# A change to a kernel

A Trainium2 kernel in raw Bass. Each change is traced through the code before it is run; then its result is given, and at the end why.

## The inputs

From the reference program:

~~~python
D_MODEL = 1024
BATCH = 1
SEQ = 512
DEPTH = 2
N_MIXERS = 2
NORM_EPS = 1e-6
MLA_HEADS = 8
MLA_Q_LORA = 384
MLA_KV_LORA = 256
MLA_NOPE = 128
MLA_ROPE = 64
MLA_V = 128
ROPE_THETA = 10000.0
ATTN_QBLOCK = 128
HG_HEADS = 8
HG_DK = D_MODEL // HG_HEADS
HG_DV = D_MODEL // HG_HEADS
HG_CHUNK = 64
PEER_HEADS = 8
PEER_NKEYS = 128
PEER_EXPERTS = PEER_NKEYS * PEER_NKEYS
PEER_QDIM = 256
PEER_HALF = PEER_QDIM // 2
PEER_TOPK = 16
PEER_TBLOCK = 128
kernel_name = 'hybrid_mla_hgrn2_peer'
_drawn_inputs = setup_inputs
def setup_inputs(seed: int = 0) -> dict:
    key = jax.random.key(seed)
    ks = jax.random.split(key, 20)
    n_a = (DEPTH + N_MIXERS - 1) // N_MIXERS
    n_b = DEPTH // N_MIXERS
    F = HG_HEADS * HG_DK
    E = HG_HEADS * HG_DV
    def nrm(k, shape, scale):
        return jax.random.normal(k, shape, jnp.float32) * scale
    def gain(k, shape):
        return 1.0 + 0.02 * jax.random.normal(k, shape, jnp.float32)
    return {
        'x': nrm(ks[0], (BATCH, SEQ, D_MODEL), 1.0),
        'positions': jnp.broadcast_to(jnp.arange(SEQ, dtype=jnp.int32), (BATCH, SEQ)),
        'ln_mix': gain(ks[1], (DEPTH, D_MODEL)),
        'ln_ffn': gain(ks[2], (DEPTH, D_MODEL)),
        'ln_final': gain(ks[3], (D_MODEL,)),
        'mla_w_in': nrm(ks[4], (n_a, D_MODEL, MLA_Q_LORA + MLA_KV_LORA + MLA_ROPE), D_MODEL ** -0.5),
        'mla_q_norm': gain(ks[5], (n_a, MLA_Q_LORA)),
        'mla_w_q_up': nrm(ks[6], (n_a, MLA_Q_LORA, MLA_HEADS * (MLA_NOPE + MLA_ROPE)), MLA_Q_LORA ** -0.5),
        'mla_kv_norm': gain(ks[7], (n_a, MLA_KV_LORA)),
        'mla_w_kv_up': nrm(ks[8], (n_a, MLA_KV_LORA, MLA_HEADS * (MLA_NOPE + MLA_V)), MLA_KV_LORA ** -0.5),
        'mla_w_out': nrm(ks[9], (n_a, MLA_HEADS * MLA_V, D_MODEL), (MLA_HEADS * MLA_V) ** -0.5),
        'hg_w_in': nrm(ks[10], (n_b, D_MODEL, 2 * F + 2 * E), D_MODEL ** -0.5),
        'hg_lb': nrm(ks[11], (DEPTH, F), 0.5),
        'hg_out_norm': gain(ks[12], (n_b, E)),
        'hg_w_out': nrm(ks[13], (n_b, E, D_MODEL), E ** -0.5),
        'peer_w_q': nrm(ks[14], (DEPTH, D_MODEL, PEER_HEADS * PEER_QDIM), D_MODEL ** -0.5),
        'peer_sub_keys': nrm(ks[15], (DEPTH, PEER_HEADS, 2, PEER_NKEYS, PEER_HALF), PEER_HALF ** -0.5),
        'peer_u': nrm(ks[16], (DEPTH, PEER_EXPERTS, D_MODEL), D_MODEL ** -0.5),
        'peer_v': nrm(ks[17], (DEPTH, PEER_EXPERTS, D_MODEL), (PEER_HEADS * PEER_TOPK) ** -0.5),
    }
def setup_inputs(seed=0):
    import zlib
    import numpy as np
    out = dict(_drawn_inputs(seed))
    spreads = {}
    factors = {'ln_mix': 3.158,
     'ln_ffn': 41.147,
     'ln_final': 9.027,
     'mla_q_norm': 8.0,
     'mla_kv_norm': 8.0,
     'hg_out_norm': 18.052}
    for name, (base, spread) in spreads.items():
        noise = np.random.default_rng([zlib.crc32(name.encode()), seed]).standard_normal(out[name].shape)
        drawn = base * np.exp(spread * noise) if base else spread * noise
        out[name] = __import__('jax').numpy.asarray(drawn.astype(out[name].dtype))
    for name, factor in factors.items():
        out[name] = (out[name] * factor).astype(out[name].dtype)
    return out
~~~

## The kernel

This version passes the check below. Parts that the changes do not touch are left out, as marked.

~~~python
from contextlib import ExitStack
import numpy as np
import concourse.bass as bass
from concourse import mybir
ALU = mybir.AluOpType
ACT = mybir.ActivationFunctionType
AX = mybir.AxisListType
F32 = mybir.dt.float32
F32R = mybir.dt.float32r
BF16 = mybir.dt.bfloat16
F16 = mybir.dt.float16
I32 = mybir.dt.int32
U32 = mybir.dt.uint32
P = 128
SEQ, DM = 512, 1024
TT = SEQ // P
KC = DM // P
HEADS = 8
EPS = 1e-6
Q_LORA, KV_LORA, NOPE, ROPE = 384, 256, 128, 64
QC, VC = Q_LORA // P, KV_LORA // P
ATT_SCALE = float(NOPE + ROPE) ** -0.5
THETA = 10000.0
NKEYS, TOPK = 128, 16
HK = HEADS * TOPK
LEVELS = 7
LOWEST = -3.0e38
# ... lines 28 to 33 left out
RING = 4
# ... lines 35 to 46 left out
BASE, N_TILES = {}, 0
for _name, _n in STREAM:
    BASE[_name] = N_TILES
# ... lines 50 to 60 left out
class Banks:
    def __init__(self):
        self.bank, self.before, self.ready, self.frees = {}, {}, {}, {}
        self.signals = 0
        self.count = {"act": 0, "dve": 0, "exp": 0, "state": 0, "kd": 0, "sum": 0}
        self.turn, self.last = {}, {}
    def add(self, key, frees, tile=None, banks=tuple(range(8))):
        n = self.turn.get(banks, 0)
        self.turn[banks] = n + 1
        bank = self.bank[key] = banks[n % len(banks)]
        self.before[key] = self.last.get(bank)
        self.last[bank] = key
        if tile is None:
            self.signals += 1
            self.ready[key] = ("ps_ready", self.signals)
        else:
            self.ready[key] = ("tile_used", tile + 1)
        self.count[frees] += 1
        self.frees[key] = (frees, self.count[frees])
# ... lines 80 to 95 left out
def plan():
    b = Banks()
    def norm(k):
        for c in range(KC):
            b.add(("xT", k, c), "dve")
    def eight(name, last_tile, frees):
        for n in range(8):
# ... lines 103 to 111 stand in the diff
    for m in range(8):
        end = 2 * m + 1
        b.add(("k_up", m), "act", BASE["k_up"] + end // 8 if end % 8 == 7 else None)
    eight("v_up", BASE["v_up"] + VC - 1, "act")
    for n in range(4 * HEADS + 2):
        if n < 4 * HEADS:
            b.add(("s", n), "exp", None, (0, 1, 2))
        if n >= 2:
            b.add(("pT", n - 2), "act", None, (3, 4, 5))
            if n % 4 == 1:
                b.add(("o", (n - 2) // 4), "dve", None, (6, 7))
# ... lines 123 to 149 left out
def model(nc, x, pos, consts, masks, gains, fgain, mla_t, hg_t, pq_t, keys_t, u_t, v_t, out):
    jobs = plan()
    ctx = ExitStack()
    with ctx:
# ... lines 154 to 156 left out
        def sem(name):
            if name not in sems:
                sems[name] = ctx.enter_context(nc.semaphore(name))
            return sems[name]
# ... lines 161 to 168 left out
        resid = sb("resid", [P, TT, DM])
# ... lines 170 to 173 left out
        stat = sb("stat", [P, 16])
# ... lines 175 to 184 left out
        def cut(offset, *shape):
            n = int(np.prod(shape))
            ap = arena[:, offset:offset + n]
            if len(shape) == 1:
                return ap
            names = "abcd"[:len(shape)]
            return ap.rearrange(f"p ({' '.join(names)}) -> p {' '.join(names)}", **dict(zip(names, shape)))
        zT = cut(0, 7, SEQ)
        cosT, sinT = cut(3584, SEQ), cut(4096, SEQ)
        tmp = cut(4608, 4, SEQ)
        qn, kn = cut(6656, HEADS, SEQ), cut(10752, HEADS, SEQ)
        qr, kr = cut(14848, 4, SEQ), cut(16896, SEQ)
# ... lines 197 to 203 stand in the diff
        gate_ld = cut(4096, 2, SEQ, GF)
        scores = cut(4096, TT, 16, NKEYS)
        val = cut(12288, 16, TOPK)
        ixu = cut(12544, 16, TOPK).bitcast(U32)
# ... lines 208 to 231 left out
        lbt = cut(R0 + 5504, 4, KC)
        final_gain = cut(0, DM)
        final = cut(1024, TT, DM)
        ps_ready, tile_used = sem("ps_ready"), sem("tile_used")
# ... lines 236 to 241 stand in the diff
        gate_loaded = [sem(f"gate_loaded{n}") for n in range(2)]
        gelu_done = sem("gelu_done")
        gate_moved = sem("gate_moved")
        gates_made = sem("gates_made")
        onehots = sem("onehots")
        def PSb(key):
            return PS[:, jobs.bank[key], :]
        def ready(eng, key):
            name, count = jobs.ready[key]
            eng.wait_ge(sem(name), count)
        def free(ins, key):
            return ins.then_inc(freed[jobs.frees[key][0]], 1)
        def was_freed(eng, key):
            frees, count = jobs.frees[key]
            eng.wait_ge(freed[frees], count)
        blocks = {
            "z": mla_t, "pq0": pq_t[0], "u0": u_t[0], "v0": v_t[0], "hg_q": hg_t, "pq1": pq_t[1],
            "u1": u_t[1], "v1": v_t[1],
# ... lines 260 to 262 left out
        def _(sp):
            def load_tile(n, src, slot):
                if not isinstance(n, int) or n >= RING:
                    sp.wait_ge(lo_ready, n - (RING - 1))
                sp.dma_start(w_raw[:, slot, :], src).then_inc(landed[slot], 16)
            def load_range(name, count, first=0):
# ... lines 269 to 280 stand in the diff
                was_freed(sp, ("mla_out", 7) if layer == 0 else ("hg_out", 7))
                sp.dma_start(keysT, keys_t[layer]).then_inc(sem("keys_in"), 16)
                load_range(f"pq{layer}", 16)
                def store_act(c, j):
                    sp.wait_ge(gelu_done, c + (NKEYS * layer + 4 + 1))
                    sp.dma_start(acts_dram[bass.ds(c, 1)].rearrange("a p n -> (a p) n"),
                                 act_st[:, j, :]).then_inc(act_stored[j], 16)
                def store_gates(turn, b):
                    groups = HALF_TOK // 4
                    sp.wait_ge(gate_moved, turn * (2 * groups) + (b + 1) * groups + SEQ // 4 * layer + 2)
                    sp.dma_start(
# ... lines 292 to 322 left out
                for j in range(H_SLOTS):
                    sp.wait_ge(act_stored[j], 16 * TURNS * (layer + 1))
                for b in range(2):
                    sp.wait_ge(gate_stored[b], 16 * (TURNS - ROUTED_TURN) * (layer + 1))
                def v_turn(i, first):
                    for j in range(UNROLL):
                        if not (first and j < RING):
                            load_v(i * UNROLL + j, j)
                        if j % GF == 0:
                            b = j // GF
                            if not first:
                                sp.wait_ge(sem("product_made"), i * UNROLL + (j - GF + NKEYS * layer))
# ... lines 335 to 337 left out
                        if not first:
                            sp.wait_ge(sem("product_made"), i * UNROLL + (j - UNROLL + 1 + NKEYS * layer))
# ... lines 340 to 347 left out
            sp.wait_ge(sem("final_free"), 1)
            sp.dma_start(final_gain, fgain.partition_broadcast(P)).then_inc(sem("fgain_in"), 16)
            for t in range(TT):
                sp.wait_ge(sem("final_made"), t + 1)
                sp.dma_start(out[t * P:(t + 1) * P, :], final[:, t, :]).then_inc(sem("out_done"), 16)
            sp.wait_ge(sem("out_done"), 16 * TT)
        @block.gpsimd
        def _(pool):
            def low(n, slot):
                pool.wait_ge(hi_ready, n + 1)
                pool.tensor_tensor(w_lo[:, slot, :], w_raw[:, slot, :], f32(w_hi[:, slot, :]),
                                   ALU.subtract).then_inc(lo_ready, 1)
# ... lines 360 to 365 left out
        def _(act):
            step = [0]
            def chain(ins):
                step[0] += 1
                ins.then_inc(sem("act_step"), 1)
                act.wait_ge(sem("act_step"), step[0])
            def high(n, slot, lap):
                act.wait_ge(landed[slot], lap * 16 + 16)
                if not isinstance(n, int) or n >= RING:
                    act.wait_ge(tile_used, n - (RING - 1))
                act.activation(w_hi[:, slot, :], w_raw[:, slot, :], ACT.Copy).then_inc(hi_ready, 1)
            def next_high(n):
# ... lines 378 to 417 stand in the diff
            for m in range(16):
                if m < 8:
                    ready(act, ("q_up", m))
                    free(act.activation(qn[:, m, :], PSb(("q_up", m)), ACT.Copy), ("q_up", m))
                for b in range(3 * m, 3 * m + 3):
                    if b % 8 == 7:
                        next_high(BASE["q_up"] + b // 8)
            for m in range(8):
                ready(act, ("k_up", m))
# ... lines 427 to 435 left out
            def exponent(n):
                w = (n % 4 + 1) * P
                act.wait_ge(sem("bias"), n + 1)
                free(act.activation(prob[:, n % 2, 0:w], PSb(("s", n))[:, 0:w], ACT.Exp,
                                    bias=stat[:, 12 + n % 2:13 + n % 2], scale=ATT_SCALE,
                                    accum_out=stat[:, 14 + n % 2:15 + n % 2]), ("s", n))
            for n in range(2):
                exponent(n)
            for n in range(4 * HEADS):
                h, qt = n // 4, n % 4
                ready(act, ("pT", n))
                if qt == 0 and h >= 2:
                    ready(act, ("o", h - 2))
                free(act.activation(pT[:, h % 2, 0:qt + 1, qt * P:(qt + 1) * P],
                                    PSb(("pT", n))[:, 0:(qt + 1) * P].rearrange("p (j q) -> p j q", q=P),
                                    ACT.Copy), ("pT", n))
                if n + 2 < 4 * HEADS:
                    exponent(n + 2)
                if n >= 6 and (n - 6) % 4 == 0 or n == 4 * HEADS - 1:
                    for hh in ([(n - 6) // 4] if n < 4 * HEADS - 1 else [HEADS - 1]):
                        ready(act, ("o", hh))
                        act.activation(x_hi[:, hh, :], PSb(("o", hh)), ACT.Copy).then_inc(sem("o_high"), 1)
            for n in range(8):
                next_high(BASE["mla_out"] + n)
            def experts(layer):
                bu, bv, bq = BASE[f"u{layer}"], BASE[f"v{layer}"], BASE[f"pq{layer}"]
                if layer == 0:
                    act.sem_inc(gelu_done, 4)
                    act.sem_inc(gate_moved, 2)
                norm(2 * layer + 1)
                for n in range(16):
                    ready(act, (f"pq{layer}", n))
                    if n >= 2:
                        ready(act, (f"sc{layer}", n - 2))
                    free(act.activation(qT[:, n % 2, :], PSb((f"pq{layer}", n)), ACT.Copy),
                         (f"pq{layer}", n))
                    next_high(bq + n)
# ... lines 473 to 480 left out
                def move_gates(turn, q):
# ... lines 482 to 485 left out
                    act.activation(
                        gate_st[:, b].rearrange("p g t f -> p t g f")[:, 4 * k:4 * k + 4],
                        PS[:, 4 + q % 2, :].rearrange("p (t g f) -> p t g f", t=4, f=GF),
                        ACT.Copy, scale=1.0 / GATE_UNIT).then_inc(gate_moved, 1)
# ... lines 490 to 504 left out
                def product_high(c, j):
                    act.wait_ge(sem("product_made"), c + (NKEYS * layer + 1))
# ... lines 507 to 512 left out
                def v_turn(i, n):
                    for j in range(n):
                        high(i * UNROLL + (bv + j + RING), (bv + j) % RING,
                             i * (UNROLL // RING) + (bv + j + RING) // RING)
                        product_high(i * UNROLL + (j + RING), j)
                with act.Fori(0, TURNS - 1) as i:
                    v_turn(i, UNROLL)
                v_turn(TURNS - 1, RING)
                for c in range(NKEYS - RING, NKEYS):
                    next_high(bv + c)
            experts(0)
            norm(2)
            for n in range(8):
                ready(act, ("hg_q", n))
                free(act.activation(gq[:, n, :], PSb(("hg_q", n)), ACT.Silu), ("hg_q", n))
                next_high(BASE["hg_q"] + n)
            for n in range(8):
                ready(act, ("hg_f", n))
                ins = free(act.activation(gb[:, n, :], PSb(("hg_f", n)), ACT.Sigmoid), ("hg_f", n))
                next_high(BASE["hg_f"] + n)
            for n in range(8):
                ready(act, ("hg_g", n))
                free(act.activation(gg_[:, n, :], PSb(("hg_g", n)), ACT.Silu), ("hg_g", n))
                next_high(BASE["hg_g"] + n)
# ... lines 537 to 552 left out
            for h in range(HEADS):
# ... lines 554 to 558 left out
                for k in range(8):
# ... lines 560 to 568 left out
                    if k == 2:
                        ready(act, ("kd", h))
# ... lines 571 to 574 left out
            head_out(HEADS - 1)
            for h in range(HEADS):
                was_freed(act, ("hss", h))
                act.activation(gk[:, h, :], gk[:, h, :], ACT.Sqrt).then_inc(sem("head_root"), 1)
            for h in range(HEADS):
                act.wait_ge(sem("gated"), h + 1)
                act.activation(x_hi[:, h, :], gq[:, h, :], ACT.Copy).then_inc(sem("gated_high"), 1)
            for n in range(8):
                next_high(BASE["hg_out"] + n)
            experts(1)
            rstd_of_resid(4)
        @block.vector
        def _(dve):
            step = [0]
            def chain(ins):
                step[0] += 1
                ins.then_inc(sem("dve_step"), 1)
# ... lines 592 to 594 left out
            def mean_square(k, t):
                dve.wait_ge(sem("squares"), TT * k + t + 1)
                dve.tensor_scalar(stat[:, 4 + t:5 + t], stat[:, t:t + 1], 1.0 / DM, EPS, ALU.mult, ALU.add)\
                   .then_inc(sem("mean"), 1)
# ... lines 599 to 630 stand in the diff
            chain(dve.tensor_scalar(angle, turns, const[:, C_INV:C_INV + 1], None, ALU.mult))
            for n in range(2):
                r = tmp[:, n, :]
                chain(dve.tensor_scalar(turns, angle, INV_2PI, 0.25 * n, ALU.mult, ALU.add))
                chain(dve.tensor_scalar(turns, turns, ROUNDER, None, ALU.add))
                chain(dve.tensor_scalar(turns, turns, ROUNDER, None, ALU.subtract))
                chain(dve.scalar_tensor_tensor(r, turns, -TWO_PI[0], angle, ALU.mult, ALU.add))
                chain(dve.scalar_tensor_tensor(r, turns, -TWO_PI[1], r, ALU.mult, ALU.add))
                chain(dve.scalar_tensor_tensor(r, turns, -TWO_PI[2], r, ALU.mult, ALU.add))
                if n == 1:
                    chain(dve.tensor_scalar(r, r, 0.5 * np.pi, None, ALU.add))
# ... lines 642 to 648 stand in the diff
                    return
                free(dve.tensor_tensor(tmp[:, 2, :], swapped, sinT, ALU.mult), key)
                was_freed(dve, key)
                chain(dve.tensor_tensor(dst, dst, tmp[:, 2, :], ALU.add))
            for m in range(5):
                was_freed(dve, ("z", m))
                dve.tensor_tensor(qn[:, m, :], zT[:, m, :], zT[:, m, :], ALU.mult)\
# ... lines 656 to 664 stand in the diff
                     ("zss", n))
                was_freed(dve, ("zss", n))
                dve.sem_inc(sem("latent_mean"), 1)
            for n in range(2):
                dve.wait_ge(sem("latent_root"), n + 1)
                chain(dve.reciprocal(tmp[:, n, :], tmp[:, n, :]))
            for m in range(5):
                g = G_AT["q"] + m if m < QC else G_AT["kv"] + m - QC
# ... lines 673 to 682 stand in the diff
            was_freed(dve, ("q_up", 11))
            for j in range(4):
                ready(dve, ("q_up", 12 + j))
                rotate(qr[:, j, :], None, PSb(("q_up", 12 + j)), ("q_up", 12 + j))
            dve.sem_inc(sem("rotated"), 1)
            def row_max(n):
                qt = n % 4
                s = PSb(("s", n))
                ready(dve, ("s", n))
# ... lines 692 to 695 left out
                dve.tensor_scalar(stat[:, 12 + n % 2:13 + n % 2], stat[:, 4 + n % 2:5 + n % 2],
                                  -ATT_SCALE, None, ALU.mult).then_inc(sem("bias"), 1)
            for n in range(2):
                row_max(n)
            for n in range(4 * HEADS):
                w = (n % 4 + 1) * P
                was_freed(dve, ("s", n))
                chain(dve.reciprocal(stat[:, 6 + n % 2:7 + n % 2], stat[:, 14 + n % 2:15 + n % 2]))
                dve.tensor_scalar(prob[:, n % 2, 0:w], prob[:, n % 2, 0:w], stat[:, 6 + n % 2:7 + n % 2],
                                  None, ALU.mult).then_inc(sem("prob"), 1)
# ... lines 706 to 708 left out
                    h = (n - 7) // 4
                    dve.wait_ge(sem("o_high"), h + 1)
                    free(dve.tensor_tensor(x_lo[:, h, :], PSb(("o", h)), f32(x_hi[:, h, :]), ALU.subtract),
                         ("o", h))
# ... lines 713 to 719 stand in the diff
                    for g in range(groups):
                        ins = dve.max(values(g)[:, part], source(g))
                    chain(ins)
                    for g in range(groups):
                        ins = dve.max_index(places(g)[:, part], values(g)[:, part], source(g))
                    if half == 0:
                        for g in range(groups):
                            ins = dve.match_replace(source(g), values(g)[:, part], source(g), LOWEST)
                    chain(ins)
            def route(layer, t):
# ... lines 730 to 741 left out
                for s in range(2):
                    chain(dve.tensor_tensor(hot, wide(halff[:, s, :], [P, HK, TOPK], 2),
                                            wide(iota[:, 0:TOPK], [P, HK, TOPK], 1), ALU.is_equal))
                    chain(dve.tensor_tensor(picked.rearrange("p (h k) a -> p h k a", h=HEADS), cand,
                                            wide(i4[:, :, s], full, 2), ALU.mult))
                    chain(dve.tensor_reduce(ids[:, s, t, :], picked, AX.X, ALU.add))
                chain(dve.tensor_copy(gsum[:, 0:HEADS], top[:, t, :, 0]))
                dve.tensor_tensor(top[:, t], top[:, t], wide(gsum[:, 0:HEADS], [P, HEADS, TOPK], 2),
# ... lines 750 to 756 stand in the diff
                                         .rearrange("p (t k) -> p t k", t=TT)), (f"sc{layer}", n))
                was_freed(dve, (f"sc{layer}", 15))
                for t in range(TT):
                    route(layer, t)
                dve.wait_ge(sem("top_less_max"), TT * (layer + 1))
                dve.sem_inc(sem("routed"), 1)
                dve.wait_ge(sem("top_exp"), layer + 1)
                flat = top.rearrange("p t h k -> p (t h) k")
                chain(dve.tensor_reduce(gsum, flat, AX.X, ALU.add))
# ... lines 766 to 776 left out
                dve.sem_inc(sem("routeT"), 1)
                with dve.Fori(0, TURNS - ROUTED_TURN) as i:
                    dve.tensor_copy(window, routeT[:, :, bass.ds(i * TOK, TOK)]).then_inc(sem("window"), 1)
                    dve.wait_ge(sem("window"), i + ((TURNS - ROUTED_TURN) * layer + 1))
                    for k in range(TOK):
# ... lines 782 to 785 left out
                        for w in range(2):
                            ins = dve.tensor_scalar(onehot2[:, k % 8, w, :], iota16, window[:, 1, k:k + 1],
                                                    window[:, 2 + w, k:k + 1], ALU.is_equal, ALU.mult)
                        if k % 4 == 3:
                            ins.then_inc(onehots, 1)
                    dve.wait_ge(onehots, i * (TOK // 4) + (TOK // 4 + SEQ // 4 * layer))
                def make_product(i, j):
# ... lines 793 to 796 left out
                    if not isinstance(i, int) or j >= RING:
                        dve.wait_ge(sem("product_low"), i * UNROLL + (j - RING + 1 + NKEYS * layer))
                    dve.tensor_tensor(product[:, j % RING, :], act_st[:, j, :], gate_ld[:, b, :, j % GF],
                                      ALU.mult).then_inc(sem("product_made"), 1)
                def product_low(c, j):
                    dve.wait_ge(sem("product_high"), c + (NKEYS * layer + 1))
# ... lines 803 to 806 left out
                    make_product(0, j)
                    product_low(j - 1, j - 1)
                with dve.Fori(1, TURNS) as i:
                    for j in range(UNROLL):
# ... lines 811 to 819 stand in the diff
            both = gain[:, G_AT["lb0"]:G_AT["lb0"] + 2 * KC].rearrange("p (s k) -> p s k", s=2)
            dve.tensor_tensor(lbt[:, 0:2, :], both, wide(lbt[:, 2, :], [P, 2, KC], 1), ALU.subtract)\
               .then_inc(sem("bound_less_max"), 1)
            dve.wait_ge(sem("bound_exp"), 1)
            chain(dve.tensor_tensor(lbt[:, 2, :], lbt[:, 0, :], lbt[:, 1, :], ALU.add))
            chain(dve.reciprocal(lbt[:, 2, :], lbt[:, 2, :]))
            chain(dve.tensor_tensor(lbt[:, 0:2, :], lbt[:, 0:2, :], wide(lbt[:, 2, :], [P, 2, KC], 1), ALU.mult))
            chain(dve.tensor_tensor(lbt[:, 1, :], lbt[:, 0, :], lbt[:, 1, :], ALU.add))
            chain(dve.tensor_tensor(lbt[:, 1, :], lbt[:, 1, :], lbt[:, 0, :], ALU.subtract))
            chain(dve.tensor_scalar(lbt[:, 3, :], lbt[:, 1, :], -1.0, 1.0, ALU.mult, ALU.add))
# ... lines 830 to 844 left out
            def take_diff(n):
# ... lines 846 to 852 left out
                if k == 0:
                    b4 = chunked(gb[:, h, :])
                    ins = dve.tensor_tensor(chunked(d), b4[:, :, P - 1:P].broadcast_to([P, TT, P]), b4,
                                            ALU.subtract)
                else:
                    m = P >> k
                    bb = gb[:, h, :].rearrange("p (b m) -> p b m", m=2 * m)
                    ins = dve.tensor_tensor(d.rearrange("p (b m) -> p b m", m=2 * m), bb,
                                            bb[:, :, m - 1:m].broadcast_to([P, SEQ // (2 * m), 2 * m]),
                                            ALU.subtract)
                ins.then_inc(sem("level_diff"), 1)
            def scale_level(n):
# ... lines 865 to 867 left out
                if k == 0:
                    dve.tensor_tensor(kdec, gk[:, h, :], d, ALU.mult).then_inc(sem("k_decayed"), 1)
# ... lines 870 to 875 left out
                for half, src in enumerate((gk, gq)):
                    ins = dve.tensor_tensor(halves(xx[:, x % 2, :])[:, :, half],
                                            halves(src[:, h, :])[:, :, half], halves(d)[:, :, half], ALU.mult)
                ins.then_inc(sem("level_x"), 1)
# ... lines 880 to 887 left out
            def states(h):
# ... lines 889 to 893 left out
                for c in (1, 2):
                    ins = dve.scalar_tensor_tensor(state[:, c, :], state[:, c - 1, :],
# ... lines 896 to 898 left out
            def head_square(h):
                was_freed(dve, ("ho", h))
                dve.tensor_tensor(gk[:, h, :], gq[:, h, :], gq[:, h, :], ALU.mult).then_inc(sem("head_sq"), 1)
# ... lines 902 to 915 left out
            for n in range(8 * HEADS):
# ... lines 917 to 929 left out
                if k == 7:
                    dve.wait_ge(sem("level_x"), (h + 1) * LEVELS)
                    dve.tensor_tensor(gq[:, h, :], gq[:, h, :], e_all[:, h % 2, :], ALU.mult)\
# ... lines 933 to 937 left out
            for h in range(HEADS):
                dve.wait_ge(sem("head_root"), h + 1)
                chain(dve.reciprocal(gk[:, h, :], gk[:, h, :]))
                dve.tensor_tensor(gq[:, h, :], gq[:, h, :], gk[:, h, :], ALU.mult).then_inc(sem("gated"), 1)
# ... lines 942 to 957 stand in the diff
                if jobs.before[key] is not None:
                    was_freed(pe, jobs.before[key])
            def end(mm, key):
                mm.then_inc(sem(jobs.ready[key][0]), 1)
            def three(ps, wh, wl, xh, xl, start, stop):
# ... lines 963 to 980 stand in the diff
                for kc in range(kcs):
                    tile = BASE[name] + kc
                    pe.wait_ge(lo_ready, tile + 1)
                    x_wait(kc)
                    rows(lambda n: PSb((name, n)), tile % RING, x_at + kc, kc == 0, kc == kcs - 1,
                         (lambda mm, n: end(mm, (name, n))) if kc == kcs - 1 else None)
            def rows(bank, slot, xc, start, stop, signal):
                for n in range(8):
                    t, w = slice(n // 2 * P, n // 2 * P + P), slice(n % 2 * 512, n % 2 * 512 + 512)
                    mm = three(bank(n), x_hi[:, xc, t], x_lo[:, xc, t], w_hi[:, slot, w],
# ... lines 991 to 995 left out
            def norm(k):
                for t in range(TT):
                    pe.wait_ge(sem("scaled"), TT * k + t + 1)
                    for c in range(KC):
                        if t == 0:
                            begin(("xT", k, c))
                        mm = pe.transpose(PSb(("xT", k, c))[:, t * P:(t + 1) * P],
# ... lines 1003 to 1019 stand in the diff
                    for kc in range(kcs):
# ... lines 1021 to 1026 stand in the diff
                                   x_hi[:, x_at + kc, :], x_lo[:, x_at + kc, :], kc == 0, kc == kcs - 1)
                        if b % 8 == 7 and kc < kcs - 1:
# ... lines 1029 to 1034 stand in the diff
            was_freed(pe, ("v_up", 7))
            for n in range(4 * HEADS + 2):
                if n < 4 * HEADS:
                    h, qt = n // 4, n % 4
                    w, q, part = (qt + 1) * P, slice(qt * P, qt * P + P), slice(h % 2 * 64, h % 2 * 64 + 64)
                    begin(("s", n))
                    s = PSb(("s", n))[:, 0:w]
                    pe.matmul(s, qn[:, h, q], kn[:, h, 0:w], start=True, stop=False)
                    end(pe.matmul(s, qr[part, h // 2, q], kr[part, 0:w], start=False, stop=True), ("s", n))
                if n >= 2:
# ... lines 1045 to 1052 left out
                    if qt == 3:
# ... lines 1054 to 1058 left out
                        end(mm, ("o", h))
            token_major("mla_out", 8, 0, lambda kc: was_freed(pe, ("o", kc)))
            def experts(layer):
                bu, bv, bq = BASE[f"u{layer}"], BASE[f"v{layer}"], BASE[f"pq{layer}"]
                if layer == 0:
                    pe.sem_inc(gates_made, 2)
                norm(2 * layer + 1)
                pe.wait_ge(sem("keys_in"), 16 * (layer + 1))
                for n in range(17):
                    if n < 16:
# ... lines 1069 to 1075 stand in the diff
                        was_freed(pe, (f"pq{layer}", n - 1))
                        for t in range(TT):
                            mm = pe.matmul(PSb(key)[:, t * P:(t + 1) * P], qT[:, (n - 1) % 2, t * P:(t + 1) * P],
                                           keysT[:, n - 1, :], start=True, stop=True)
                        end(mm, key)
                was_freed(pe, (f"sc{layer}", 15))
                def u_tile(i, j):
                    c = i * UNROLL + j
                    pe.wait_ge(lo_ready, c + (bu + 1))
                    pe.wait_ge(gelu_done, c + (NKEYS * layer + 1))
                    across(PS[:, j % 4, :], (bu + j) % RING).then_inc(tile_used, 1)
# ... lines 1087 to 1110 left out
                pe.wait_ge(gelu_done, NKEYS * (layer + 1) + 4)
                pe.wait_ge(gate_moved, SEQ // 4 * (layer + 1) + 2)
                def v_tile(i, j, start=False, signal=None):
                    c = i * UNROLL + j
                    pe.wait_ge(lo_ready, c + (bv + 1))
                    pe.wait_ge(sem("product_low"), c + (NKEYS * layer + 1))
                    rows(lambda n: PSb((f"v{layer}", n)), (bv + j) % RING, j % RING, start,
                         signal is not None, signal)
# ... lines 1119 to 1121 left out
                    for j in range(UNROLL):
                        v_tile(i, j)
                for j in range(UNROLL):
                    v_tile(TURNS - 1, j, signal=(lambda mm, n: end(mm, (f"v{layer}", n)))
# ... lines 1126 to 1134 stand in the diff
                if what == "kd":
                    begin(("kd", h))
                    pe.wait_ge(sem("k_decayed"), h + 1)
                    for c in range(TT):
                        mm = pe.transpose(PSb(("kd", h))[:, c * P:(c + 1) * P], kdec[:, c * P:(c + 1) * P],
                                          ident)
                    end(mm, ("kd", h))
                elif what == "a":
                    begin(("a", h, p))
# ... lines 1144 to 1180 left out
            token_major("hg_out", 8, 0, lambda kc: pe.wait_ge(sem("gated_low"), kc + 1))
# ... lines 1182 to 1211 left out
def kernel(**inputs):
# ... lines 1213 to 1221 left out
    q_up = a["mla_w_q_up"][0].reshape(Q_LORA, HEADS, NOPE + ROPE)
# ... lines 1223 to 1252 left out
~~~

## The check

Each version is built for the chip and then run in the instruction-level simulator with its race detector on. The run must end, and the outputs must be finite and agree with the reference within bounds. A version can fail by a data race, a semaphore race, a deadlock, NaN or inf, wrong values, a read of memory that it has not written, or a refusal by the build. The simulator fills memory that was never written with NaN and refuses most reads of bytes that still belong to an earlier tile.

## Change 1, to the kernel above

~~~diff
--- before.py
+++ after.py
@@ -103,9 +103,10 @@
             b.add((name, n), frees, last_tile if n == 7 else None)
     norm(0)
     for m in range(7):
+        if m == 6:
+            b.add(("zss", 0), "dve")
+            b.add(("zss", 1), "dve")
         b.add(("z", m), "dve" if m >= 5 else "act", BASE["z"] + m)
-    b.add(("zss", 0), "dve")
-    b.add(("zss", 1), "dve")
     for m in range(16):
         end = 3 * m + 2
         b.add(("q_up", m), "act" if m < 8 else "dve", BASE["q_up"] + end // 8 if end % 8 == 7 else None)
@@ -197,7 +198,7 @@
         vtok = cut(17408, TT, DM)
         pT = cut(21504, 2, TT, SEQ)
         prob = cut(0, 2, SEQ)
-        posi = cut(21504, SEQ).bitcast(I32)
+        posi = tmp[:, 1, :].bitcast(I32)
         scaled = cut(21504, TT, DM)
         act_st = cut(0, H_SLOTS, SEQ)
         gate_st = cut(4096, 2, GG, HALF_TOK, GF)
@@ -236,6 +237,7 @@
         freed = {who: sem(f"{who}_freed") for who in ("act", "dve", "exp", "state", "kd", "sum")}
         hi_ready, lo_ready = sem("hi_ready"), sem("lo_ready")
         landed = [sem(f"landed{n}") for n in range(RING)]
+        x_in = [sem(f"x_in{t}") for t in range(TT)]
         act_stored = [sem(f"act_stored{n}") for n in range(H_SLOTS)]
         act_loaded = [sem(f"act_loaded{n}") for n in range(H_SLOTS)]
         gate_stored = [sem(f"gate_stored{n}") for n in range(2)]
@@ -269,12 +271,14 @@
                 tiles = blocks[name]
                 for k in range(first, first + count):
                     load_tile(BASE[name] + k, tiles[k], (BASE[name] + k) % RING)
-            sp.dma_start(resid[:, :, :], x.rearrange("(t p) d -> p t d", p=P)).then_inc(sem("x_in"), 16)
+            for t in range(TT):
+                sp.dma_start(resid[:, t, :], x[t * P:(t + 1) * P, :]).then_inc(x_in[t], 16)
             sp.dma_start(const[:, :], consts).then_inc(sem("const_in"), 16)
             sp.dma_start(gain[:, :], gains).then_inc(sem("gain_in"), 16)
+            load_range("z", 2)
+            sp.dma_start(posi, pos.partition_broadcast(P)).then_inc(sem("pos_in"), 16)
+            load_range("z", 23, 2)
             sp.dma_start(mask_bits[:, :], masks).then_inc(sem("mask_in"), 16)
-            sp.dma_start(posi, pos.partition_broadcast(P)).then_inc(sem("pos_in"), 16)
-            load_range("z", 25)
             def experts(layer):
                 u, v = blocks[f"u{layer}"], blocks[f"v{layer}"]
                 bu, bv = BASE[f"u{layer}"], BASE[f"v{layer}"]
@@ -378,40 +382,44 @@
                 if n + RING < N_TILES:
                     high(n + RING, n % RING, (n + RING) // RING)
             def rstd_of_resid(k):
-                if k == 0:
-                    act.wait_ge(sem("x_in"), 16)
-                for t in range(TT):
-                    if k >= 1:
-                        act.wait_ge(sem("resid_done"), TT * (k - 1) + t + 1)
-                    act.activation(scaled[:, t, :], resid[:, t, :], ACT.Square,
-                                   accum_out=stat[:, t:t + 1]).then_inc(sem("squares"), 1)
-                for t in range(TT):
-                    act.wait_ge(sem("mean"), TT * k + t + 1)
-                    act.activation(stat[:, 8 + t:9 + t], stat[:, 4 + t:5 + t], ACT.Sqrt)\
-                       .then_inc(sem("root"), 1)
+                for t in range(TT + 1):
+                    if t < TT:
+                        if k >= 1:
+                            act.wait_ge(sem("resid_done"), TT * (k - 1) + t + 1)
+                        else:
+                            act.wait_ge(x_in[t], 16)
+                        act.activation(scaled[:, t, :], resid[:, t, :], ACT.Square,
+                                       accum_out=stat[:, t:t + 1]).then_inc(sem("squares"), 1)
+                    if t >= 1:
+                        act.wait_ge(sem("mean"), TT * k + t)
+                        act.activation(stat[:, 7 + t:8 + t], stat[:, 3 + t:4 + t], ACT.Sqrt)\
+                           .then_inc(sem("root"), 1)
             def norm(k):
                 rstd_of_resid(k)
+                if k == 0:
+                    for n in range(RING):
+                        high(n, n, 0)
+                    act.wait_ge(sem("gain_in"), 16)
                 for c in range(KC):
                     g = G_AT[["mix0", "ffn0", "mix1", "ffn1"][k]] + c
                     ready(act, ("xT", k, c))
                     act.activation(x_hi[:, c, :], PSb(("xT", k, c)), ACT.Copy,
                                    scale=gain[:, g:g + 1]).then_inc(sem("x_high"), 1)
-            for n in range(RING):
-                high(n, n, 0)
-            act.wait_ge(sem("gain_in"), 16)
+            norm(0)
             for n in range(2):
                 act.wait_ge(sem("angle"), n + 1)
                 act.activation([sinT, cosT][n], tmp[:, n, :], ACT.Sin).then_inc(sem("sines"), 1)
-            act.wait_ge(sem("pos_read"), 1)
-            norm(0)
             for m in range(7):
                 if m < 5:
                     ready(act, ("z", m))
                     free(act.activation(zT[:, m, :], PSb(("z", m)), ACT.Copy), ("z", m))
                 next_high(BASE["z"] + m)
-            for n in range(2):
-                act.wait_ge(sem("latent_mean"), n + 1)
-                act.activation(tmp[:, n, :], tmp[:, n, :], ACT.Sqrt).then_inc(sem("latent_root"), 1)
+                if m == 5:
+                    for n in range(2):
+                        act.wait_ge(sem("latent_mean"), n + 1)
+                        act.activation(tmp[:, n, :], tmp[:, n, :], ACT.Sqrt)\
+                           .then_inc(sem("latent_root"), 1)
+            ready(act, ("z", 6))
             for m in range(5):
                 act.wait_ge(sem("latent"), m + 1)
                 act.activation(x_hi[:, m, :], zT[:, m, :], ACT.Copy).then_inc(sem("latent_high"), 1)
@@ -599,32 +607,36 @@
             def reciprocal_root(k, t):
                 dve.wait_ge(sem("root"), TT * k + t + 1)
                 chain(dve.reciprocal(stat[:, t:t + 1], stat[:, 8 + t:9 + t]))
-            def norm(k):
-                if k == 0:
-                    dve.wait_ge(sem("x_in"), 16)
-                for t in range(TT):
-                    mean_square(k, t)
-                for t in range(TT):
-                    reciprocal_root(k, t)
-                    ins = dve.tensor_scalar(scaled[:, t, :], resid[:, t, :], stat[:, t:t + 1], None, ALU.mult)
-                    ins.then_inc(sem("scaled"), 1)
+            def scale_rows(k, t):
+                reciprocal_root(k, t)
+                dve.tensor_scalar(scaled[:, t, :], resid[:, t, :], stat[:, t:t + 1], None, ALU.mult)\
+                   .then_inc(sem("scaled"), 1)
+            def norm(k, name=None, scale=scale_rows):
+                for t in range(TT + 2):
+                    if name is not None and t < TT:
+                        add_to_resid(name, t)
+                    if 1 <= t <= TT:
+                        mean_square(k, t - 1)
+                    if t >= 2:
+                        scale(k, t - 2)
+                if scale is not scale_rows:
+                    return
                 for c in range(KC):
                     g = G_AT[["mix0", "ffn0", "mix1", "ffn1"][k]] + c
                     dve.wait_ge(sem("x_high"), KC * k + c + 1)
                     free(dve.scalar_tensor_tensor(x_lo[:, c, :], PSb(("xT", k, c)), gain[:, g:g + 1],
                                                   f32(x_hi[:, c, :]), ALU.mult, ALU.subtract),
                          ("xT", k, c))
-            def add_to_resid(name, k):
-                for n in range(8):
-                    part = resid[:, n // 2, (n % 2) * 512:(n % 2) * 512 + 512]
+            def add_to_resid(name, t):
+                for n in (2 * t, 2 * t + 1):
+                    part = resid[:, t, (n % 2) * 512:(n % 2) * 512 + 512]
                     ready(dve, (name, n))
                     free(dve.tensor_tensor(part, part, PSb((name, n)), ALU.add), (name, n))
-                    if n % 2 == 1:
-                        was_freed(dve, (name, n))
-                        dve.sem_inc(sem("resid_done"), 1)
+                was_freed(dve, (name, 2 * t + 1))
+                dve.sem_inc(sem("resid_done"), 1)
+            norm(0)
             dve.wait_ge(sem("pos_in"), 16)
             dve.wait_ge(sem("const_in"), 16)
-            dve.wait_ge(sem("gain_in"), 16)
             angle, turns = tmp[:, 2, :], tmp[:, 3, :]
             dve.tensor_copy(turns, posi).then_inc(sem("pos_read"), 1)
             dve.wait_ge(sem("pos_read"), 1)
@@ -642,7 +654,6 @@
                 dve.tensor_scalar(r, r, PI_BELOW, -PI_BELOW, ALU.min, ALU.max).then_inc(sem("angle"), 1)
             dve.wait_ge(sem("sines"), 2)
             chain(dve.tensor_scalar(sinT, sinT, const[:, C_SGN:C_SGN + 1], None, ALU.mult))
-            norm(0)
             def rotate(dst, raw, swapped, key):
                 if raw is not None:
                     chain(dve.tensor_tensor(dst, raw, cosT, ALU.mult))
@@ -656,9 +667,6 @@
                    .then_inc(sem("latent_sq"), 1)
             ready(dve, ("z", 5))
             free(dve.tensor_tensor(kr, PSb(("z", 5)), cosT, ALU.mult), ("z", 5))
-            was_freed(dve, ("z", 5))
-            ready(dve, ("z", 6))
-            rotate(kr, None, PSb(("z", 6)), ("z", 6))
             for n, width in enumerate((Q_LORA, KV_LORA)):
                 ready(dve, ("zss", n))
                 free(dve.tensor_scalar(tmp[:, n, :], PSb(("zss", n)), 1.0 / width, EPS, ALU.mult, ALU.add),
@@ -673,10 +681,13 @@
                 dve.scalar_tensor_tensor(zT[:, m, :], zT[:, m, :], gain[:, g:g + 1],
                                          tmp[:, 0 if m < QC else 1, :], ALU.mult, ALU.mult)\
                    .then_inc(sem("latent"), 1)
+            ready(dve, ("z", 6))
             for m in range(5):
                 dve.wait_ge(sem("latent_high"), m + 1)
                 dve.tensor_tensor(x_lo[:, m, :], zT[:, m, :], f32(x_hi[:, m, :]), ALU.subtract)\
                    .then_inc(sem("latent_low"), 1)
+            was_freed(dve, ("z", 5))
+            rotate(kr, None, PSb(("z", 6)), ("z", 6))
             for j in range(4):
                 ready(dve, ("q_up", 8 + j))
                 free(dve.tensor_tensor(qr[:, j, :], PSb(("q_up", 8 + j)), cosT, ALU.mult), ("q_up", 8 + j))
@@ -713,7 +724,6 @@
             h = HEADS - 1
             dve.wait_ge(sem("o_high"), h + 1)
             free(dve.tensor_tensor(x_lo[:, h, :], PSb(("o", h)), f32(x_hi[:, h, :]), ALU.subtract), ("o", h))
-            add_to_resid("mla_out", 1)
             def sixteen(values, places, source, groups):
                 for half in range(2):
                     part = slice(8 * half, 8 * half + 8)
@@ -750,7 +760,7 @@
                                   ALU.subtract).then_inc(sem("top_less_max"), 1)
             def experts(layer):
                 bv = BASE[f"v{layer}"]
-                norm(2 * layer + 1)
+                norm(2 * layer + 1, "mla_out" if layer == 0 else "hg_out")
                 for n in range(16):
                     ready(dve, (f"sc{layer}", n))
                     free(dve.tensor_copy(scores[:, :, n, :], PSb((f"sc{layer}", n))
@@ -811,9 +821,8 @@
                         make_product(i, j)
                         product_low(i * UNROLL + (j - 1), (j - 1) % UNROLL)
                 product_low(NKEYS - 1, UNROLL - 1)
-                add_to_resid(f"v{layer}", 2 * layer + 2)
             experts(0)
-            norm(2)
+            norm(2, "v0")
             dve.tensor_tensor(lbt[:, 2, :], gain[:, G_AT["lb0"]:G_AT["lb0"] + KC],
                               gain[:, G_AT["lb1"]:G_AT["lb1"] + KC], ALU.max).then_inc(sem("bound"), 1)
             dve.wait_ge(sem("bound"), 1)
@@ -942,16 +951,16 @@
                 if h >= 1:
                     gated_low(h - 1)
             gated_low(HEADS - 1)
-            add_to_resid("hg_out", 3)
             experts(1)
+            dve.wait_ge(sem("product_made"), 2 * NKEYS)
             dve.sem_inc(sem("final_free"), 1)
-            for t in range(TT):
-                mean_square(4, t)
-            dve.wait_ge(sem("fgain_in"), 16)
-            for t in range(TT):
-                reciprocal_root(4, t)
+            def scale_final(k, t):
+                if t == 0:
+                    dve.wait_ge(sem("fgain_in"), 16)
+                reciprocal_root(k, t)
                 dve.scalar_tensor_tensor(final[:, t, :], resid[:, t, :], stat[:, t:t + 1], final_gain,
                                          ALU.mult, ALU.mult).then_inc(sem("final_made"), 1)
+            norm(4, "v1", scale_final)
         @block.tensor
         def _(pe):
             def begin(key):
@@ -963,18 +972,19 @@
                 pe.matmul(ps, wh, xh, start=start, stop=False)
                 pe.matmul(ps, wh, xl, start=False, stop=False)
                 return pe.matmul(ps, wl, xh, start=False, stop=stop)
-            def across(ps, slot):
+            def across(ps, slot, normed=None):
                 for kc in range(KC):
+                    if normed is not None:
+                        was_freed(pe, ("xT", normed, kc))
                     w = slice(kc * P, (kc + 1) * P)
                     mm = three(ps, w_hi[:, slot, w], w_lo[:, slot, w], x_hi[:, kc, :], x_lo[:, kc, :],
                                kc == 0, kc == KC - 1)
                 return mm
-            def projection(name, count):
-                for m in range(count):
-                    n = BASE[name] + m
-                    pe.wait_ge(lo_ready, n + 1)
-                    begin((name, m))
-                    end(across(PSb((name, m)), n % RING), (name, m))
+            def projection(name, m, normed=None):
+                n = BASE[name] + m
+                pe.wait_ge(lo_ready, n + 1)
+                begin((name, m))
+                end(across(PSb((name, m)), n % RING, normed if m == 0 else None), (name, m))
             def token_major(name, kcs, x_at, x_wait):
                 for n in range(8):
                     begin((name, n))
@@ -1003,17 +1013,17 @@
                                           scaled[:, t, c * P:(c + 1) * P], ident)
                         if t == TT - 1:
                             end(mm, ("xT", k, c))
-                was_freed(pe, ("xT", k, KC - 1))
             pe.wait_ge(sem("const_in"), 16)
             norm(0)
-            projection("z", 7)
+            for k in range(6):
+                projection("z", k, 0)
             for n, ms in enumerate((range(0, QC), range(QC, QC + VC))):
                 begin(("zss", n))
                 for m in ms:
                     pe.wait_ge(sem("latent_sq"), m + 1)
                     mm = pe.matmul(PSb(("zss", n)), ones, qn[:, m, :], start=m == ms[0], stop=m == ms[-1])
                 end(mm, ("zss", n))
-            pe.wait_ge(sem("latent_low"), 5)
+            projection("z", 6)
             def blocks_of(name, count, kcs, x_at):
                 for m in range(count):
                     begin((name, m))
@@ -1021,6 +1031,8 @@
                         b = kcs * m + kc
                         n = BASE[name] + b // 8
                         w = slice(b % 8 * P, b % 8 * P + P)
+                        if name == "q_up" and m == 0:
+                            pe.wait_ge(sem("latent_low"), kc + 1)
                         if b % 8 == 0:
                             pe.wait_ge(lo_ready, n + 1)
                         mm = three(PSb((name, m)), w_hi[:, n % RING, w], w_lo[:, n % RING, w],
@@ -1029,6 +1041,7 @@
                             mm.then_inc(tile_used, 1)
                     end(mm, (name, m))
             blocks_of("q_up", 16, QC, 0)
+            pe.wait_ge(sem("latent_low"), QC + VC)
             blocks_of("k_up", 8, VC, QC)
             token_major("v_up", VC, QC, lambda kc: None)
             pe.wait_ge(sem("rotated"), 1)
@@ -1069,7 +1082,7 @@
                         key = (f"pq{layer}", n)
                         pe.wait_ge(lo_ready, bq + n + 1)
                         begin(key)
-                        end(across(PSb(key), (bq + n) % RING), key)
+                        end(across(PSb(key), (bq + n) % RING, 2 * layer + 1 if n == 0 else None), key)
                     if n >= 1:
                         key = (f"sc{layer}", n - 1)
                         begin(key)
@@ -1126,9 +1139,9 @@
                            if j == UNROLL - 1 else None)
             experts(0)
             norm(2)
-            projection("hg_q", 8)
-            projection("hg_f", 8)
-            projection("hg_g", 8)
+            for name in ("hg_q", "hg_f", "hg_g"):
+                for m in range(8):
+                    projection(name, m, 2 if name == "hg_q" else None)
             token_major("hg_i", 8, 0, lambda kc: None)
             was_freed(pe, ("hg_i", 7))
             for what, h, p in recurrence():
~~~

### Trace

1. Hunks in order.
- Plan: `("zss",0/1)` move before `("z",6)`, changing banks, `ps_ready`/`tile_used` order and `dve` counts.
- `posi` moves to `tmp[:, 1, :]` (words 5120 to 5631).
- SP: `x_in` becomes four semaphores; the load order changes, with `posi` after z tile 1 and `mask_bits` after tile 24.
- ACT: `rstd_of_resid` interleaves; `high(0..3)` and `gain_in` move inside `norm(0)`; sines come after it; the `pos_read` wait goes; latent roots sit at m == 5; `ready(act, ("z", 6))` is new.
- DVE: `norm` folds in `add_to_resid` per t; the `x_in` and `gain_in` waits go; the z6 rotation moves after the x_lo writes.
- DVE end: `final_free` comes before the v1 adds; `scale_final` is new.
- PE: `across` waits on xT per kc; z6 runs after zss; `latent_low` is waited per kc.

2. Plan banks. xT takes 0..7, z0..z5 take 0..5, zss takes 6 and 7, z6 takes 0, q_up m takes (1+m)%8. The total is unchanged, so k_up and later keep their banks. PE issues z0..z5, zss0, zss1, z6, matching the signal order. DVE frees z5, zss0, zss1, then z6 in `rotate`, then q_up 8: the same order as the counts. `begin(("z",6))` waits for z0, freed by ACT. q_up 4, 5, 6, 7 wait for z5, zss0, zss1, z6; the last is freed after the five x_lo writes, which need no q_up. No cycle there.

3. Does the z section lock? ACT at m=5 does `next_high(5)` (tile_used >= 6), then waits `latent_mean`. That needs PE's zss, which needs `latent_sq` 5, which needs z0..z4 freed; ACT has freed them. Tile 6 was made high by `next_high(2)`, so z6 can run. `next_high(6)` then needs tile_used 7, which z6 gives. It moves.

4. Can latent data overwrite x_hi/x_lo while z6 reads them? ACT has `ready(act, ("z", 6))` and DVE `ready(dve, ("z", 6))`, both tile_used >= 7, before their first writes. The earlier DVE read of x_hi in norm 0 is ordered too, because z0 waited for every xT. PE at q_up m=0 waits `latent_low` 1, 2, 3 for kc 0..2; later m reuse those chunks; `latent_low` 5 precedes k_up, which reads chunks 3 and 4.

5. `posi` in tmp 1. The DMA is the first writer of those bytes. DVE waits `pos_in`, copies to tmp 3, and waits `pos_read`; tmp 1 is rewritten only as `r` at n=1. ACT's Square into `scaled` (21504..25599) no longer meets posi, so the dropped ACT wait loses nothing. zss writes to tmp 0/1 come after `dve.wait_ge(sem("sines"), 2)`. The moved rotation writes tmp 2, while tmp 0/1 hold the roots, and kr is read by PE only after `rotated`. The bitcast is between 4-byte types.

6. Removed waits. DVE reads resid at k=0 only after `mean` and `root`, which stem from `squares`, whose ACT instruction waited `x_in[t]`. `gain` is first read by DVE after `x_high`, and ACT passed `gain_in` before it. Both are ordered through a semaphore chain.

7. Mask load position. SP issues it after tile 24, whose load needs lo_ready >= 21, so tile 20 must be high: `next_high(16)`, needing v_up's last tile used. Could attention wait on the mask first? After attention ACT covers tiles 17..24 only, and the attention loops print no `next_high`, so 15 and 16 fall in the omitted lines before `exponent`. v_up depends on no mask in printed lines. The mask wait itself is in omitted lines; no printed line before attention has it. Tiles 2..24 still number 23.

8. Interleaved norm by hand, k=1. ACT: square 0 (resid_done >= 1), square 1 (>= 2), mean >= 5, Sqrt stat[8] from stat[4]; at the last trip, t=4, mean >= 8 and stat[11] from stat[7]. DVE: add 0; add 1, mean_square 0 (squares >= 5); add 2, mean_square 1, scale 0 (root >= 5); t=5 gives scale 3 only. Each wait refers to something the other side does without waiting back. Columns of different t are disjoint, and `reciprocal_root` overwrites stat[t] after the mean/root round trip.

9. PE at k=1: `scaled` 5 may arrive before mla_out 6 and 7 are freed. `begin` waits for those banks' keys, and DVE's add 3 does not depend on PE's transposes. dve frees stay in order 2t, 2t+1. `was_freed(dve, (name, 2 * t + 1))` makes each resid block complete before it is read. Is scaled[0] overwritten while PE still reads pT? Readiness of mla_out 0 follows every o matmul in PE order, and the Trainium skill's TensorE page says matmuls complete in program order. The remaining mla_out and v matmuls read x_hi, x_lo and weights, not `scaled`.

10. Per-kc xT waits. The first projection waits xT 0..7 one by one, immediately before each chunk's use; freed xT means x_lo is written, hence x_hi as well. Later projections follow in PE order. pq n=0 and hg_q m=0 pass the right normed numbers, 1/3 and 2. `0` is handled by `is not None`.

11. Early `final_free`. final_gain occupies 0..1023, the bytes of act_st slots 0 and 1; final is 1024..5119, over act_st and gate_ld. Their last reader is `make_product`. `dve.wait_ge(sem("product_made"), 2 * NKEYS)` is 256, every product of both layers, so all reads are done and the loads they waited for have landed. Where `product` lives is left out, but the final `product_low(NKEYS - 1, ...)` waits for `product_high` of the last product, and v1 readiness needs `product_low`'s count before final is written. What remains is a product buffer in 0..1023 meeting the gain DMA, but act_st occupies those words during the same loop, so it cannot lie there. `scale_final` waits `fgain_in` at its first call; resid_done reaches 16 for k=4.

12. First weights. ACT's `high(0..3)` comes after the squares; DVE's scaling in norm needs only squares and roots, PE's transposes need scaled and `const_in`. SP stalls at tile 4 on lo_ready 1, but x, const, gain and posi are issued earlier. Three extra semaphores are small against the 256 on the core, of which some are reserved, though the total is not printed.

13. Weighing. No printed line yields a failure. The riskiest new access is the fgain DMA into act_st's bytes during PE's v1 tail, closed by the wait for `product_made` 256; next is latent data into x_hi beside z6, closed by `ready(act, ("z", 6))`. The residue of doubt is the omitted mask wait and the omitted buffers. The forecast is a pass.

Verdict before the run: it passes the check (chance of passing: 88 in 100).

### Result

The version deadlocked.

~~~text
DeadlockException: Deadlock detected!
simulate(): machine quiescent with 9 timeline(s) still parked — deadlock:
  Core 0: DVE waits for ACT, ACT waits for SP, SP waits for DVE.
  The program has branches, so an instruction said to be still to come may never run.
  Core 0: DVE is stuck at I-4336 (TensorScalarPtr, kernel.py:605): squares (Sem152) is 4 and must be >= 5. ACT I-1934 (Activation, kernel.py:391) would add 1, but comes 10 instructions after I-1920, where ACT is stuck; 15 more instructions would add to it.
  Core 0: ACT is stuck at I-1920 (EventSemaphore, just before kernel.py:380): landed1 (Sem111) is 96 and must be >= 112. SP I-109 (DMACopy, kernel.py:269) would add 16, but comes 1 instruction after I-107, where SP is stuck; 41 more instructions would add to it.
  Core 0: SP is stuck at I-107 (DMACopy, kernel.py:286): dve_freed (Sem103) is 32 and must be >= 36. DVE I-4338 (TensorTensor, kernel.py:634) would add 1, but comes 1 instruction after I-4336, where DVE is stuck; 147 more instructions would add to it.
  Core 0: PE is stuck at I-8514 (EventSemaphore, just before kernel.py:1012): scaled (Sem181) is 4 and must be >= 5. DVE I-4348 (TensorScalarPtr, kernel.py:612) would add 1, but comes 6 instructions after I-4336, where DVE is stuck; 11 more instructions would add to it.
  Core 0: PL is stuck at I-1573 (TensorTensor, ker
~~~

## Trying a fix

ACT waits for `landed1` 112: slot 1, lap 6, tile 25, the first of `pq0`, wanted by `next_high` for `mla_out` tile 4. SP would load it, but waits first for `dve_freed` 36, `("mla_out", 7)`. DVE has freed `mla_out` 0 to 3 (count 32) and waits in `mean_square` for `squares` 5, which ACT gives only after those `next_high` calls. Formerly all eight adds preceded any such wait; calling `add_to_resid` inside `norm` set the cycle off. The PL entry is cut. A repair must load four `pq` tiles before SP's wait, keeping the interleaving and the guard of `keysT`. Four is exact for ACT, and tile 8 would need PE past `keys_in`. The shared `experts` mends `hg_out` as well.

~~~diff
--- before.py
+++ after.py
@@ -283,7 +283,8 @@
                 u, v = blocks[f"u{layer}"], blocks[f"v{layer}"]
                 bu, bv = BASE[f"u{layer}"], BASE[f"v{layer}"]
+                load_range(f"pq{layer}", RING)
                 was_freed(sp, ("mla_out", 7) if layer == 0 else ("hg_out", 7))
                 sp.dma_start(keysT, keys_t[layer]).then_inc(sem("keys_in"), 16)
-                load_range(f"pq{layer}", 16)
+                load_range(f"pq{layer}", 16 - RING, RING)
                 def store_act(c, j):
                     sp.wait_ge(gelu_done, c + (NKEYS * layer + 4 + 1))
~~~

The four early loads wait only for `lo_ready` of `mla_out` or `hg_out` tiles, which PE's use of earlier tiles allows without a DVE add. ACT then reaches its squares, DVE finishes the adds, and SP loads `keysT`. Tile order and count stay at sixteen, and `lo_ready` still guards each `w_raw` slot. The doubt left is a similar SP wait in the omitted lines before `hg_q`, or a later race that the deadlock hid; a pass is likelier. Chance of passing: 83 in 100.

The patched version passed the check.

The run confirms that the cycle is gone in both layers and that it hid no later fault that the check finds; the patched version was not run on a chip. The patch cures the fault: SP now issues four loads in a place where ACT can use them. It gives up no printed overlap, since the adds stay inside `norm` and `keysT` keeps its guard. The try's "must" is too strong: by the printed lines, ACT could instead make the last four `next_high` calls of `mla_out`, and likewise of `hg_out`, after its squares, since PE needs only the first four of them to finish that projection. That order was not run.

## Why change 1 failed

The rule that decides the case comes from the code: each engine meets its waits in stream order, so a load placed behind a wait cannot serve work that this wait itself depends on. Before the change, DVE's run of adds, free of any wait for ACT's squares, protected the same SP and ACT lines. The skill's hang page names an unsatisfiable set of semaphore waits as a cause, so a chip would hang as well (not run).

The trace in hindsight. Step 8 went wrong. It says "Each wait refers to something the other side does without waiting back", but it began ACT at square 0 and never asked what ACT must finish first. The calls of `next_high` printed just before `experts(layer)` stand between attention and that square.

Step 7 does name those calls, by their arguments: "After attention ACT covers tiles 17..24 only". That serves its own question about the mask load, but the trace never carried it further: `high(n + RING, n % RING, (n + RING) // RING)` covers tiles 21 to 28, and the last four belong to pq0.

Step 9 says "DVE's add 3 does not depend on PE's transposes". That is true, but add 2 already follows `mean_square(1, 0)`, which waits for ACT's first square.

Following the load of tile 25 back to SP's `was_freed`, and that to DVE's adds 2 and 3, would have closed the cycle on printed lines, so step 13's "No printed line yields a failure" is false. The trace never visited the first lines of SP's `experts`, which the change left untouched.

To carry over. When a loop that freed buffers is interleaved with a wait on another engine that it did not have before, list every wait on those frees, including ones in unchanged code. Then follow what the other engine must finish before its signal, counting prefetches such as `n + RING` by the tile they really need.
